# A change to a kernel

A Trainium2 kernel in raw Bass. Each change is traced through the code before it is run; then its result is given, and at the end why.

## The inputs

From the reference program:

~~~python
D_MODEL = 1024
BATCH = 1
SEQ = 512
DEPTH = 2
HEAD_DIM = 64
GROUP_HEADS = 4
GROUP_WIDTH = GROUP_HEADS * HEAD_DIM
N_MIXERS = 4
MIX_WIDTH = N_MIXERS * GROUP_WIDTH
DIFF_HALF = HEAD_DIM // 2
MLSTM_CHUNK = 64
MLSTM_CONV = 4
HGRN_KEY = 64
HGRN_CHUNK = 16
NSA_KV_DIM = HEAD_DIM
CMP_LEN = 32
CMP_STRIDE = 16
SEL_BLOCK = 64
SEL_TOPK = 16
WINDOW = 512
Q_BLOCK = 128
N_GROUPS = 4
EXPERTS_PER_GROUP = 8
TOPK_IN_GROUP = 2
D_EXPERT = 256
EPS = 1e-6
NEG_INF = -1e30
LB_FLOOR = 1e-30
F32 = jnp.float32
IN_WIDTHS = (
    GROUP_WIDTH, GROUP_WIDTH, GROUP_WIDTH,
    GROUP_WIDTH, GROUP_WIDTH, GROUP_WIDTH, GROUP_HEADS, GROUP_HEADS, GROUP_WIDTH,
    GROUP_HEADS * HGRN_KEY, GROUP_HEADS * HGRN_KEY, GROUP_WIDTH, GROUP_WIDTH,
    GROUP_WIDTH, 6 * NSA_KV_DIM, 3 * GROUP_HEADS,
)
IN_COLS = sum(IN_WIDTHS)
kernel_name = "hymba_style_diffattn_mlstm_hgrn2_nsa_hmoe"
~~~

The reference program's inputs, by name, type and shape:

~~~text
x: float32 [1, 512, 1024]
norm_mix: float32 [2, 1024]
norm_ffn: float32 [2, 1024]
w_in: float32 [2, 1024, 3476]
w_out: float32 [2, 1024, 1024]
diff_q_gain: float32 [2, 32]
diff_k_gain: float32 [2, 32]
diff_lambda: float32 [2, 4, 32]
diff_sub_gain: float32 [2, 4, 64]
mlstm_conv: float32 [2, 4, 512]
mlstm_gate_bias: float32 [2, 2, 4]
mlstm_out_gain: float32 [2, 4, 64]
hgrn_lower_bounds: float32 [2, 256]
hgrn_out_gain: float32 [2, 4, 64]
nsa_cmp_pos: float32 [2, 2, 32, 64]
nsa_cmp_w1: float32 [2, 2, 2048, 64]
nsa_cmp_w2: float32 [2, 2, 64, 64]
nsa_q_gain: float32 [2, 64]
nsa_k_gain: float32 [2, 3, 64]
nsa_out_gain: float32 [2, 4, 64]
moe_w_group: float32 [2, 1024, 4]
moe_b_group: float32 [2, 4]
moe_w_expert: float32 [2, 1024, 32]
moe_b_expert: float32 [2, 32]
moe_w_gate: float32 [2, 4, 8, 1024, 256]
moe_w_up: float32 [2, 4, 8, 1024, 256]
moe_w_down: float32 [2, 4, 8, 256, 1024]
~~~

## The kernel

This version passes the check below. Parts that the changes do not touch are left out, as marked.

~~~python
import math
from contextlib import ExitStack
import numpy as np
import concourse.bass as bass
from concourse import mybir
F32 = mybir.dt.float32
I32 = mybir.dt.int32
ALU = mybir.AluOpType
ACT = mybir.ActivationFunctionType
AX = mybir.AxisListType
LAYERS, SEQ, DIM = 2, 512, 1024
P = 128
NC = SEQ // P
KD = DIM // P
HEADS, HD = 4, 64
GW = HEADS * HD
HALF = HD // 2
IN_COLS = 3476
EPS = 1e-6
NEG = -1e30
CMP_LEN, CMP_STRIDE = 32, 16
NCMP = (SEQ - CMP_LEN) // CMP_STRIDE + 1
EXPERTS, GROUPS, PER_GROUP, FF = 32, 4, 8, 256
HB = 32
NB = SEQ // HB
LEVELS = 5
LN_SPLIT = 2.0 ** 50
AQ, AK, AV, BV, BI, BF, BO, CI, CG, DQ, KS, VS, KW, VW, DG, PW = (
    0, 256, 512, 768, 1024, 1028, 1032, 1288, 1544, 1800, 2056, 2120, 2184, 2248, 2312, 2324)
W_IN = [(0, 512), (2824, 384), (3208, 268), (512, 256), (768, 512), (1800, 512), (1280, 260), (1540, 260),
        (2312, 512)]
PROJ = [
# ... lines 33 to 42 left out
LOADS = len(W_IN) + 2
R_DQ, R_DK, R_NQ, R_NK, R_OG, R_BG, R_BE, R_LAM, RW = 0, 32, 64, 128, 320, 1344, 1348, 1380, 1508
C_NM, C_NF, C_CONV, C_POS, C_LB, C_GB, CW = 0, 8, 16, 32, 64, 68, 70
K_ID, K_LVL, K_CAUS, K_CMPB, K_CMPV, K_SEG, K_IOTA, KW_ALL = (
    0, 128, 896, 1024, 1520, 1644, 2156, 2164)
MAPS = []
# ... lines 49 to 54 left out
ITERS = [(m, c) for m in range(len(MAPS)) for c in range(NC)]
ST = 1200
MOE_UNROLL = 2
MOE_TILES = 12 * MOE_UNROLL
MOE_TURNS = EXPERTS // MOE_UNROLL
WOFF = [0, 512, 896, 1152]
ROOTS = 5
# ... lines 62 to 71 left out
def psum_plan():
    at, n = {}, 0
    def add(key):
        nonlocal n
        at[key] = n
        n += 1
    for l in range(LAYERS):
# ... lines 79 to 100 left out
        for kind, i in attention_order():
# ... lines 102 to 129 left out
        at[(l, "moe")] = n
        n += MOE_TILES * MOE_TURNS
    return at
class Steps:
    def __init__(self, eng, own):
        self.eng, self.own, self.n = eng, own, {}
    def count(self, ins, sem):
        ins.then_inc(sem, 1)
        self.n[id(sem)] = self.n.get(id(sem), 0) + 1
        return self.n[id(sem)]
    def then(self, ins, sem=None):
        sem = self.own if sem is None else sem
        self.eng.wait_ge(sem, self.count(ins, sem))
def build(nc, d, out):
    ctx = ExitStack()
    with ctx:
        def sb(name, shape, dt=F32):
            return ctx.enter_context(nc.sbuf_tensor(name, shape, dt))
        def sem(name):
            return ctx.enter_context(nc.semaphore(name))
        X = sb("X", [P, NC, DIM])
        hT = sb("hT", [P, KD, SEQ])
        K = sb("K", [P, KW_ALL])
        R = sb("R", [P, RW])
        C = sb("C", [P, CW])
        M = sb("area", [P, 39008])
        st = sb("stats", [P, ST])
        def area(a, shape):
            n = int(np.prod(shape))
            v = M[:, a:a + n]
            if len(shape) == 2:
                v = v.rearrange("p (a b) -> p a b", a=shape[0])
            if len(shape) == 3:
                v = v.rearrange("p (a b c) -> p a b c", a=shape[0], b=shape[1])
            return v
        tok = area(0, [NC, DIM])
        Pn = area(4096, [NC, PW])
        wring = area(13392, [2, KD, 512])
        bias = area(21584, [8, 512])
        QKT = area(25680, [8, SEQ])
# ... lines 170 to 181 left out
        WT = area(25680, [2, 1280])
        D = area(28240, [2, SEQ])
        E = area(35932, [2, SEQ])
# ... lines 185 to 191 left out
        A = area(31836, [HEADS, SEQ])
        St = area(21584, [2, 16, P])
        ering = area(0, [2, 6144])
        h2n = area(24576, [NC, DIM])
        actT = area(28672, [2, 2, SEQ])
        sil = area(30720, [2, SEQ])
        wr = area(31744, [KD, 36])
        rt = area(32100, [NC, 36])
        ident = K[:, K_ID:K_ID + P]
        caus = K[:, K_CAUS:K_CAUS + P]
        psum = [ctx.enter_context(nc.psum_tensor(f"bank{i}", [P, 512], F32)) for i in range(8)]
        at = psum_plan()
        at_st = [0]
        def small(*shape):
            n = int(np.prod(shape))
            v = st[:, at_st[0]:at_st[0] + n]
            at_st[0] += n
            if len(shape) == 2:
                v = v.rearrange("p (a b) -> p a b", a=shape[0])
            if len(shape) == 3:
                v = v.rearrange("p (a b c) -> p a b c", a=shape[0], b=shape[1])
            return v
# ... lines 214 to 223 left out
        rbest, rsecond, rmark, gprob, rx1 = (small(NC) for _ in range(5))
        ghot, rx0 = small(NC, GROUPS), small(NC, GROUPS)
        hot1, hot2, l8 = (small(NC, PER_GROUP) for _ in range(3))
        rx = (rx0, rx1)
        gate = small(NC, GROUPS, PER_GROUP)
        assert at_st[0] <= ST
        names = """h2_ready const_in x_in par_in w1_in bias_in wr_in out_done
# ... lines 231 to 234 left out
        full = [sem(f"bank_full{i}") for i in range(8)]
        free = [sem(f"bank_free{i}") for i in range(8)]
        w_in_sem = [sem(f"w_in{i}") for i in range(2)]
        e_in = [sem(f"expert_in{i}") for i in range(MOE_UNROLL)]
        def take(eng, key):
            n = at[key]
            if n >= 8:
                eng.wait_ge(free[n % 8], n // 8)
            return psum[n % 8]
        def filled(ins, key):
            ins.then_inc(full[at[key] % 8], 1)
        def ready(eng, key):
            n = at[key]
            eng.wait_ge(full[n % 8], n // 8 + 1)
            return psum[n % 8]
        def release(ins, key):
            ins.then_inc(free[at[key] % 8], 1)
        def copied(eng, key):
            n = at[key]
            eng.wait_ge(free[n % 8], n // 8 + 1)
        def experts_done(eng, l):
            n = at[(l, "moe")] + MOE_TILES - 1
            eng.wait_ge(free[n % 8], n // 8 + 1 + MOE_TILES // 8 * (MOE_TURNS - 1))
        def x_ready(eng, l):
            if l:
                experts_done(eng, l - 1)
            else:
                eng.wait_ge(s["x_in"], 16)
        PTILES = []
        for g, parts in enumerate(PROJ):
            for kind, a, n, what in parts:
                for c in range(NC if kind == "n" else 1):
                    PTILES.append((g, kind, a, n, what, c, what == "kv" or len(PTILES) % 2 == 1))
        def ptile(l, g, kind, what, c):
            return (l, "pn", g, c) if kind == "n" else (l, "pt", what)
        LAST_OF = {g: ptile(0, *[(t[0], t[1], t[4], t[5]) for t in PTILES if t[0] == g][-1])[1:]
# ... lines 271 to 275 left out
        block = ctx.enter_context(nc.Block())
        @block.sync
        def _(sp):
            sp.dma_start(X[:, :, :], d["x"].rearrange("(c p) n -> p c n", p=P)).then_inc(s["x_in"], 16)
            sp.dma_start(K[:, :], d["constants"]).then_inc(s["const_in"], 16)
            def load_expert(l, e, u):
                for n, name in enumerate(("moe_w_gate", "moe_w_up")):
                    sp.dma_start(ering[:, u, 2048 * n:2048 * n + 2048].rearrange("p (k f) -> p k f", k=KD),
                                 d[name][l, bass.ds(e, 1)].rearrange("e (k p) f -> p (e k) f", p=P)) \
                        .then_inc(e_in[u], 16)
                sp.dma_start(ering[:, u, 4096:6144].rearrange("p (k f) -> p k f", k=2),
                             d["moe_w_down"][l, bass.ds(e, 1)].rearrange("e (k p) f -> p (e k) f", p=P)) \
                    .then_inc(e_in[u], 16)
            for l in range(LAYERS):
                if l:
                    experts_done(sp, l - 1)
                sp.dma_start(R[:, :], d["rows"][l:l + 1, :].to_broadcast([P, RW])).then_inc(s["par_in"], 16)
                sp.dma_start(C[:, :], d["columns"][l]).then_inc(s["par_in"], 16)
                for n in range(LOADS):
                    j = l * LOADS + n
                    if n >= 2:
                        ready(sp, (l,) + LAST_OF[n - 2])
                    if n < len(W_IN):
                        a, w = W_IN[n]
                        src = d["w_in"][l, :, a:a + w].rearrange("(k p) n -> p k n", p=P)
                    else:
                        w = 512
                        a = 512 * (n - len(W_IN))
                        src = d["w_out"][l, :, a:a + w].rearrange("(k p) n -> p k n", p=P)
                    sp.dma_start(wring[:, j % 2, :, 0:w], src).then_inc(w_in_sem[j % 2], 16)
                    if n == 1:
                        for i in range(2):
                            sp.dma_start(w1[:, i], d["nsa_cmp_w1"][l, i].rearrange("(j p) m -> p j m", p=P)) \
                                .then_inc(s["w1_in"], 16)
                        sp.dma_start(w2[0:HD, :, :], d["nsa_cmp_w2"][l].rearrange("j k m -> k j m")) \
                            .then_inc(s["w1_in"], 16)
                        sp.dma_start(bias[:, :, :], d["alibi"].rearrange("p (n m) -> p n m", n=8)) \
                            .then_inc(s["bias_in"], 16)
                copied(sp, (l, "wo", NC - 1, 1))
                sp.dma_start(wr[:, :, 0:GROUPS], d["moe_w_group"][l].rearrange("(k p) n -> p k n", p=P)) \
                    .then_inc(s["wr_in"], 16)
                sp.dma_start(wr[:, :, GROUPS:], d["moe_w_expert"][l].rearrange("(k p) n -> p k n", p=P)) \
                    .then_inc(s["wr_in"], 16)
                base = at[(l, "moe")]
                for u in range(MOE_UNROLL):
                    load_expert(l, u, u)
                with sp.Fori(0, MOE_TURNS - 1) as turn:
                    for u in range(MOE_UNROLL):
                        n = base + 12 * u + 11
                        sp.wait_ge(full[n % 8], turn * (MOE_TILES // 8) + n // 8 + 1)
                        load_expert(l, turn * MOE_UNROLL + MOE_UNROLL + u, u)
            experts_done(sp, LAYERS - 1)
            sp.dma_start(out.rearrange("(c p) n -> p c n", p=P), X[:, :, :]).then_inc(s["out_done"], 16)
            sp.wait_ge(s["out_done"], 16)
        @block.tensor
        def _(pe):
            def to_channels(l, name, src):
                for k in range(KD):
                    t = take(pe, (l, name, k))
# ... lines 335 to 337 left out
            def loaded(j):
                pe.wait_ge(w_in_sem[j % 2], 16 * (j // 2 + 1))
# ... lines 340 to 496 left out
            def experts(l):
                base = at[(l, "moe")]
                per = MOE_TILES // 8
                with pe.Fori(0, MOE_TURNS) as turn:
                    for u in range(MOE_UNROLL):
                        w = ering[:, u, :]
                        pe.wait_ge(e_in[u], turn * 48 + 48 * (l * MOE_TURNS + 1))
                        for j in range(4):
                            n = base + 12 * u + j
                            pe.wait_ge(free[n % 8], turn * per + n // 8)
                            t = psum[n % 8]
                            fh, gu = j // 2, j % 2
                            for k in range(KD):
                                a = 2048 * gu + FF * k + P * fh
                                last = pe.matmul(t[:, :], w[:, a:a + P], hT[:, k, :],
                                                 start=(k == 0), stop=(k == KD - 1))
                            last.then_inc(full[n % 8], 1)
                        for j in (1, 3):
                            n = base + 12 * u + j
                            pe.wait_ge(free[n % 8], turn * per + n // 8 + 1)
                        for j in range(8):
                            n = base + 12 * u + 4 + j
                            pe.wait_ge(free[n % 8], turn * per + n // 8)
                            t = psum[n % 8]
                            c, dh = j // 2, j % 2
                            for k in range(2):
                                last = pe.matmul(t[:, :], actT[:, u, k, c * P:(c + 1) * P],
                                                 w[:, 4096 + 1024 * k + 512 * dh:4096 + 1024 * k + 512 * dh + 512],
                                                 start=(k == 0), stop=(k == 1))
                            last.then_inc(full[n % 8], 1)
            pe.wait_ge(s["const_in"], 16)
            for l in range(LAYERS):
                pe.wait_ge(s["h_ready"], l + 1)
# ... lines 530 to 559 left out
                for k in range(KD):
                    copied(pe, (l, "h2", k))
                pe.wait_ge(s["wr_in"], 32 * (l + 1))
                t = take(pe, (l, "rt"))
                for c in range(NC):
# ... lines 565 to 568 left out
                experts(l)
        @block.scalar
        def _(act):
# ... lines 572 to 575 left out
            def root(l, u, a):
                act.wait_ge(s["mean"], ROOTS * l + u + 1)
                act.activation(a, a, ACT.Sqrt).then_inc(s["root"], 1)
            def evens(l, name, col):
                for k in range(0, KD, 2):
                    t = ready(act, (l, name, k))
# ... lines 582 to 586 left out
            act.wait_ge(s["const_in"], 16)
            for l in range(LAYERS):
                x_ready(act, l)
                squares(l, tok)
                root(l, 0, ms[:, 0:NC])
                act.wait_ge(s["par_in"], 32 * (l + 1))
                evens(l, "ht", C_NM)
                for g, kind, a, n, what, c, vector in PTILES:
# ... lines 595 to 682 left out
                base = at[(l, "moe")]
                per = MOE_TILES // 8
                with act.Fori(0, MOE_TURNS) as turn:
                    for u in range(MOE_UNROLL):
                        for fh in range(2):
                            n = base + 12 * u + 2 * fh
                            p = n + 1 - 12
                            act.wait_ge(free[p % 8], turn * per + p // 8 + 1)
                            act.wait_ge(full[n % 8], turn * per + n // 8 + 1)
                            act.activation(sil[:, fh, :], psum[n % 8][:, :], ACT.Silu).then_inc(free[n % 8], 1)
        @block.vector
        def _(dve):
# ... lines 695 to 714 left out
            def mul(o, a, c):
                return dve.tensor_tensor(o, a, c, ALU.mult)
# ... lines 717 to 1013 left out
            def route(l):
                t = ready(dve, (l, "rt"))
                release(dve.tensor_tensor(rt[:, :, :], t[:, 0:36 * NC].rearrange("p (c n) -> p c n", c=NC),
                                          R[:, R_BG:R_BG + 36].rearrange("p (o n) -> p o n", o=1)
                                          .to_broadcast([P, NC, 36]), ALU.add), (l, "rt"))
                copied(dve, (l, "rt"))
                desc = K[:, K_IOTA:K_IOTA + PER_GROUP].rearrange("p (o n) -> p o n", o=1)
                def col(v, n):
                    return v.rearrange("p (c o) -> p c o", o=1).to_broadcast([P, NC, n])
                def first_best(v, n, best, hot):
                    then(dve.tensor_reduce(best, v, AX.X, ALU.max))
                    then(dve.tensor_tensor(hot, v, col(best, n), ALU.is_equal))
                    then(mul(hot, hot, desc[:, :, PER_GROUP - n:].to_broadcast([P, NC, n])))
                    then(dve.tensor_reduce(rmark, hot, AX.X, ALU.max))
                    then(dve.tensor_tensor(hot, hot, col(rmark, n), ALU.is_equal))
                first_best(rt[:, :, 0:GROUPS], GROUPS, rbest, ghot)
                dve.tensor_tensor(rx[0], rt[:, :, 0:GROUPS], col(rbest, GROUPS), ALU.subtract).then_inc(s["rt_x"], 1)
                dve.wait_ge(s["rt_e"], 2 * l + 1)
                then(dve.tensor_reduce(gprob, rx[0], AX.X, ALU.add))
                then(dve.reciprocal(gprob, gprob))
                gh4 = ghot.rearrange("p c (g o) -> p c g o", o=1).to_broadcast([P, NC, GROUPS, PER_GROUP])
                then(mul(gate[:, :, :, :], rt[:, :, GROUPS:].rearrange("p c (g e) -> p c g e", g=GROUPS), gh4))
                then(dve.tensor_reduce(l8, gate[:, :, :, :].rearrange("p c g e -> p c e g"), AX.X, ALU.add))
                first_best(l8, PER_GROUP, rbest, hot1)
                then(dve.scalar_tensor_tensor(l8, hot1, -3e38, l8, ALU.mult, ALU.add))
                first_best(l8, PER_GROUP, rsecond, hot2)
                dve.tensor_tensor(rx[1], rsecond, rbest, ALU.subtract).then_inc(s["rt_x"], 1)
                dve.wait_ge(s["rt_e"], 2 * l + 2)
                then(dve.tensor_scalar(rbest, rx[1], 1.0, None, ALU.add))
                then(dve.reciprocal(rbest, rbest))
                then(mul(gprob, gprob, rbest))
                then(mul(rx[1], rx[1], gprob))
                then(mul(hot1, hot1, col(gprob, PER_GROUP)))
                then(mul(hot2, hot2, col(rx[1], PER_GROUP)))
                then(dve.tensor_tensor(hot1, hot1, hot2, ALU.add))
                h4 = hot1.rearrange("p c (o e) -> p c o e", o=1).to_broadcast([P, NC, GROUPS, PER_GROUP])
                then(mul(gate[:, :, :, :], h4, gh4))
            def experts(l):
                base = at[(l, "moe")]
                per = MOE_TILES // 8
                G = gate[:, :, :, :].rearrange("p c g e -> p c (g e)")
                with dve.Fori(0, MOE_TURNS) as turn:
                    for u in range(MOE_UNROLL):
                        for fh in range(2):
                            n = base + 12 * u + 2 * fh
                            dve.wait_ge(free[n % 8], turn * per + n // 8 + 1)
                            dve.wait_ge(full[(n + 1) % 8], turn * per + (n + 1) // 8 + 1)
                            mul(actT[:, u, fh, :], sil[:, fh, :], psum[(n + 1) % 8][:, :]) \
                                .then_inc(free[(n + 1) % 8], 1)
                        for j in range(8):
                            n = base + 12 * u + 4 + j
                            c, dh = j // 2, j % 2
                            dve.wait_ge(full[n % 8], turn * per + n // 8 + 1)
                            x = X[:, c, 512 * dh:512 * dh + 512]
                            dve.scalar_tensor_tensor(x, psum[n % 8][:, :],
                                                     G[:, c, bass.ds(turn * MOE_UNROLL + u, 1)], x,
                                                     ALU.mult, ALU.add).then_inc(free[n % 8], 1)
            dve.wait_ge(s["const_in"], 16)
            for l in range(LAYERS):
                x_ready(dve, l)
                normalise(l, 0, tok, s["h_ready"])
                dve.wait_ge(s["par_in"], 32 * (l + 1))
                odds(l, "ht", C_NM)
                for g, kind, a, n, what, c, vector in PTILES:
# ... lines 1078 to 1111 left out
_NAMED = ["x", "w_in", "w_out", "nsa_cmp_w1", "nsa_cmp_w2", "moe_w_group", "moe_w_expert",
          "moe_w_gate", "moe_w_up", "moe_w_down"]
def _constants():
# ... lines 1115 to 1118 left out
    s_, t_ = p[:, None], p[None, :]
# ... lines 1120 to 1126 left out
    tokens = P * np.arange(NC)[None, :, None] + p[:, None, None]
# ... lines 1128 to 1135 left out
    d = (p[:, None] + (SEQ - P) - np.arange(SEQ)[None, :]).astype(np.float32)
# ... lines 1137 to 1151 left out
def kernel(**inputs):
# ... lines 1153 to 1162 left out
    d = {n: nc.dram_tensor(n, a.shape, mybir.dt.from_np(a.dtype), kind="ExternalInput").ap()
         for n, a in arrays.items()}
    out = nc.dram_tensor("out", (SEQ, DIM), F32, kind="ExternalOutput").ap()
# ... lines 1166 to 1169 left out
~~~

## The check

Each version is built for the chip and then run in the instruction-level simulator with its race detector on. The run must end, and the outputs must be finite and agree with the reference within bounds. A version can fail by a data race, a semaphore race, a deadlock, NaN or inf, wrong values, a read of memory that it has not written, or a refusal by the build. The simulator fills memory that was never written with NaN and refuses most reads of bytes that still belong to an earlier tile.

## Change 1, to the kernel above

~~~diff
--- before.py
+++ after.py
@@ -43,8 +43,10 @@
 LOADS = len(W_IN) + 2
 R_DQ, R_DK, R_NQ, R_NK, R_OG, R_BG, R_BE, R_LAM, RW = 0, 32, 64, 128, 320, 1344, 1348, 1380, 1508
 C_NM, C_NF, C_CONV, C_POS, C_LB, C_GB, CW = 0, 8, 16, 32, 64, 68, 70
-K_ID, K_LVL, K_CAUS, K_CMPB, K_CMPV, K_SEG, K_IOTA, KW_ALL = (
-    0, 128, 896, 1024, 1520, 1644, 2156, 2164)
+K_ID, K_LVL, K_CAUS, K_CMPB, K_CMPV, K_SEG, K_IOTA = (
+    0, 128, 896, 1024, 1520, 1644, 2156)
+K_SLOT, K_BLK, K_THR, K_UP, K_FOLD, K_T2, K_T4, K_HALF, K_OOB, KW_ALL = (
+    2164, 2292, 2344, 2352, 2480, 2544, 2552, 2560, 2561, 2562)
 MAPS = []
 for _h in range(HEADS):
     for _c in range(2):
@@ -53,10 +55,12 @@
     for _c in range(2):
         MAPS.append((4 + _h // 2, 6 + _c, 64 * (_h % 2), HD, (VS, VW)[_c], HEADS + _h, 12 + _h))
 ITERS = [(m, c) for m in range(len(MAPS)) for c in range(NC)]
-ST = 1200
-MOE_UNROLL = 2
-MOE_TILES = 12 * MOE_UNROLL
-MOE_TURNS = EXPERTS // MOE_UNROLL
+ST = 1560
+SLOTS = 64
+BLOCKS = 48
+TABW = BLOCKS + 4
+OUTSIDE = 8192
+PEEL = 4
 WOFF = [0, 512, 896, 1152]
 ROOTS = 5
 def attention_order():
@@ -127,8 +131,8 @@
         for k in range(KD):
             add((l, "h2", k))
         add((l, "rt"))
-        at[(l, "moe")] = n
-        n += MOE_TILES * MOE_TURNS
+        add((l, "rk"))
+        add((l, "rb"))
     return at
 class Steps:
     def __init__(self, eng, own):
@@ -191,14 +195,35 @@
         kn = area(30800, [2, NC, P])
         A = area(31836, [HEADS, SEQ])
         St = area(21584, [2, 16, P])
-        ering = area(0, [2, 6144])
-        h2n = area(24576, [NC, DIM])
-        actT = area(28672, [2, 2, SEQ])
-        sil = area(30720, [2, SEQ])
-        wr = area(31744, [KD, 36])
-        rt = area(32100, [NC, 36])
+        wgu = area(0, [2, KD, 2 * FF])
+        wdn = area(8192, [2, 2, DIM])
+        h2n = area(13392, [NC, DIM])
+        gi = area(21584, [TABW]).bitcast(I32)
+        si = area(21636, [TABW]).bitcast(I32)
+        ebt = area(21688, [TABW])[0:1, :].bitcast(I32)
+        hots = area(21744, [NC, 2 * EXPERTS])
+        hots8 = area(21744, [2 * NC, EXPERTS])
+        rk = area(22000, [NC + 1, EXPERTS])
+        nblk = area(22160, [EXPERTS])
+        bend = area(22192, [EXPERTS])
+        bst = area(22224, [EXPERTS])
+        selsum = area(22256, [NC, EXPERTS])
+        oslot = area(22384, [2 * NC, P])
+        oblk = area(23408, [2 * NC, 3, TABW])
+        tab = area(24656, [3, TABW])
+        rtmp = area(25680, [BLOCKS * EXPERTS])
+        yc = area(25680, [NC, 2 * DIM])
+        wr = area(33872, [KD, 36])
+        rt = area(34160, [NC, 36])
+        hg = area(34304, [2, 512])
+        hgT = area(35328, [2, 4, P])
+        au = area(36352, [2, 512])
+        ysb = area(37376, [2, 512])
+        sil = area(38400, [2, P])
+        actT = area(38656, [2, P])
         ident = K[:, K_ID:K_ID + P]
         caus = K[:, K_CAUS:K_CAUS + P]
+        index = sb("index", [P, 2, 2], I32)
         psum = [ctx.enter_context(nc.psum_tensor(f"bank{i}", [P, 512], F32)) for i in range(8)]
         at = psum_plan()
         at_st = [0]
@@ -226,16 +251,24 @@
         hot1, hot2, l8 = (small(NC, PER_GROUP) for _ in range(3))
         rx = (rx0, rx1)
         gate = small(NC, GROUPS, PER_GROUP)
+        rank, blk, quot = (small(2 * NC) for _ in range(3))
+        ebf = small(TABW)
+        oblk8 = small(2 * NC, EXPERTS)
         assert at_st[0] <= ST
-        names = """h2_ready const_in x_in par_in w1_in bias_in wr_in out_done
+        names = """h2_ready h2_out sel_ready ob_ready route_ready x_new const_in x_in par_in w1_in bias_in wr_in out_done
             act_own dve_own ss mean root h_ready kvs qkn_ready ck_n cs_x cs_e cs_p gsig exp_done
             lam_d lam_e conv_m silu_m gate_a gate_b gate_r en_d vm_ready md me w_ready
             lb_a lb_b hsig hF hln hx he hqk hst hq_in sq ysq y_ready rt_x rt_e""".split()
         s = {n: sem(n) for n in names}
         full = [sem(f"bank_full{i}") for i in range(8)]
         free = [sem(f"bank_free{i}") for i in range(8)]
+        yc_in = [sem(f"yc_in{c}") for c in range(NC)]
         w_in_sem = [sem(f"w_in{i}") for i in range(2)]
-        e_in = [sem(f"expert_in{i}") for i in range(MOE_UNROLL)]
+        moe = [{n: sem(f"{n}_{l}") for n in """tr_full tr_copied au_full au_copied fold_full silu_done act_ready
+            y_full y_copied gather0 gather1 scatter0 scatter1 gu_in0 gu_in1 dn_in0 dn_in1 gather_index scatter_index""".split()}
+               for l in range(LAYERS)]
+        h_rows = nc.dram_tensor("h_rows", (2 * SEQ, 512), F32, kind="Internal").ap()
+        y_rows = nc.dram_tensor("y_rows", (4 * SEQ, 512), F32, kind="Internal").ap()
         def take(eng, key):
             n = at[key]
             if n >= 8:
@@ -252,14 +285,22 @@
         def copied(eng, key):
             n = at[key]
             eng.wait_ge(free[n % 8], n // 8 + 1)
-        def experts_done(eng, l):
-            n = at[(l, "moe")] + MOE_TILES - 1
-            eng.wait_ge(free[n % 8], n // 8 + 1 + MOE_TILES // 8 * (MOE_TURNS - 1))
         def x_ready(eng, l):
             if l:
-                experts_done(eng, l - 1)
+                eng.wait_ge(s["x_new"], l)
             else:
                 eng.wait_ge(s["x_in"], 16)
+        def pairs(eng, l):
+            eng.wait_ge(s["route_ready"], l + 1)
+            return eng.value_load(ebt[0:1, BLOCKS:BLOCKS + 1], min_val=7, max_val=BLOCKS // 2 - 1)
+        def gathered(e, u):
+            return 16 * (e // 2 + 1) if isinstance(e, int) else e * 8 + (16 - 8 * u)
+        def blocks(eng, last_pair, step):
+            for e in range(PEEL):
+                step(e, e % 2)
+            with eng.Fori(PEEL // 2, last_pair + 1) as turn:
+                for u in range(2):
+                    step(turn * 2 + u, u)
         PTILES = []
         for g, parts in enumerate(PROJ):
             for kind, a, n, what in parts:
@@ -278,31 +319,52 @@
         def _(sp):
             sp.dma_start(X[:, :, :], d["x"].rearrange("(c p) n -> p c n", p=P)).then_inc(s["x_in"], 16)
             sp.dma_start(K[:, :], d["constants"]).then_inc(s["const_in"], 16)
-            def load_expert(l, e, u):
-                for n, name in enumerate(("moe_w_gate", "moe_w_up")):
-                    sp.dma_start(ering[:, u, 2048 * n:2048 * n + 2048].rearrange("p (k f) -> p k f", k=KD),
-                                 d[name][l, bass.ds(e, 1)].rearrange("e (k p) f -> p (e k) f", p=P)) \
-                        .then_inc(e_in[u], 16)
-                sp.dma_start(ering[:, u, 4096:6144].rearrange("p (k f) -> p k f", k=2),
-                             d["moe_w_down"][l, bass.ds(e, 1)].rearrange("e (k p) f -> p (e k) f", p=P)) \
-                    .then_inc(e_in[u], 16)
+            def load_in(l, n):
+                j = l * LOADS + n
+                if n >= 2:
+                    ready(sp, (l,) + LAST_OF[n - 2])
+                if n < len(W_IN):
+                    a, w = W_IN[n]
+                    src = d["w_in"][l, :, a:a + w].rearrange("(k p) n -> p k n", p=P)
+                else:
+                    w = 512
+                    a = 512 * (n - len(W_IN))
+                    src = d["w_out"][l, :, a:a + w].rearrange("(k p) n -> p k n", p=P)
+                sp.dma_start(wring[:, j % 2, :, 0:w], src).then_inc(w_in_sem[j % 2], 16)
+            def load_experts(l):
+                m = moe[l]
+                last_pair = pairs(sp, l)
+                def step(e, u):
+                    x = sp.value_load(ebt[0:1, bass.ds(e, 1)], min_val=0, max_val=EXPERTS - 1)
+                    if not isinstance(e, int) or e >= 2:
+                        sp.wait_ge(m["au_full"], e - 1)
+                    for i, name in enumerate(("moe_w_gate", "moe_w_up")):
+                        sp.dma_start(wgu[:, u, :, FF * i:FF * (i + 1)],
+                                     d[name][l, bass.ds(x, 1)].rearrange("e (k p) f -> p (e k) f", p=P)) \
+                            .then_inc(m[f"gu_in{u}"], 16)
+                    if not isinstance(e, int) or e >= 2:
+                        sp.wait_ge(m["y_full"], e - 1)
+                    sp.dma_start(wdn[:, u, :, :],
+                                 d["moe_w_down"][l, bass.ds(x, 1)].rearrange("e (k p) f -> p (e k) f", p=P)) \
+                        .then_inc(m[f"dn_in{u}"], 16)
+                blocks(sp, last_pair, step)
+                if l + 1 < LAYERS:
+                    for i in range(2):
+                        load_in(l + 1, i)
+                for u in range(2):
+                    sp.wait_ge(m[f"scatter{u}"], last_pair * 16 + 16)
+                sp.wait_ge(m["y_full"], last_pair * 2 + 2)
+                for c in range(NC):
+                    sp.dma_start(yc[:, c, :], y_rows[4 * P * c:4 * P * (c + 1), :]
+                                 .rearrange("(p j) n -> p (j n)", j=4)).then_inc(yc_in[c], 16)
             for l in range(LAYERS):
                 if l:
-                    experts_done(sp, l - 1)
+                    sp.wait_ge(s["x_new"], l)
                 sp.dma_start(R[:, :], d["rows"][l:l + 1, :].to_broadcast([P, RW])).then_inc(s["par_in"], 16)
                 sp.dma_start(C[:, :], d["columns"][l]).then_inc(s["par_in"], 16)
                 for n in range(LOADS):
-                    j = l * LOADS + n
-                    if n >= 2:
-                        ready(sp, (l,) + LAST_OF[n - 2])
-                    if n < len(W_IN):
-                        a, w = W_IN[n]
-                        src = d["w_in"][l, :, a:a + w].rearrange("(k p) n -> p k n", p=P)
-                    else:
-                        w = 512
-                        a = 512 * (n - len(W_IN))
-                        src = d["w_out"][l, :, a:a + w].rearrange("(k p) n -> p k n", p=P)
-                    sp.dma_start(wring[:, j % 2, :, 0:w], src).then_inc(w_in_sem[j % 2], 16)
+                    if l == 0 or n >= 2:
+                        load_in(l, n)
                     if n == 1:
                         for i in range(2):
                             sp.dma_start(w1[:, i], d["nsa_cmp_w1"][l, i].rearrange("(j p) m -> p j m", p=P)) \
@@ -316,15 +378,11 @@
                     .then_inc(s["wr_in"], 16)
                 sp.dma_start(wr[:, :, GROUPS:], d["moe_w_expert"][l].rearrange("(k p) n -> p k n", p=P)) \
                     .then_inc(s["wr_in"], 16)
-                base = at[(l, "moe")]
-                for u in range(MOE_UNROLL):
-                    load_expert(l, u, u)
-                with sp.Fori(0, MOE_TURNS - 1) as turn:
-                    for u in range(MOE_UNROLL):
-                        n = base + 12 * u + 11
-                        sp.wait_ge(full[n % 8], turn * (MOE_TILES // 8) + n // 8 + 1)
-                        load_expert(l, turn * MOE_UNROLL + MOE_UNROLL + u, u)
-            experts_done(sp, LAYERS - 1)
+                sp.wait_ge(s["h2_ready"], l + 1)
+                sp.dma_start(h_rows.rearrange("(c p t) n -> p c (t n)", p=P, t=2), h2n[:, :, :]) \
+                    .then_inc(s["h2_out"], 16)
+                load_experts(l)
+            sp.wait_ge(s["x_new"], LAYERS)
             sp.dma_start(out.rearrange("(c p) n -> p c n", p=P), X[:, :, :]).then_inc(s["out_done"], 16)
             sp.wait_ge(s["out_done"], 16)
         @block.tensor
@@ -494,36 +552,80 @@
                                                  St[64 * o:64 * o + HD, hp, i, 64 * o:64 * o + HD],
                                                  start=False, stop=True, tile_position=(64 * o, j * HB))
                         filled(last, (l, "ho", c, o))
+            def route(l):
+                t = take(pe, (l, "rk"))
+                pe.wait_ge(s["sel_ready"], l + 1)
+                one = K[:, K_IOTA + PER_GROUP - 1:K_IOTA + PER_GROUP].to_broadcast([P, P])
+                for c in range(NC + 1):
+                    before = min(c, NC)
+                    for i in range(before):
+                        last = pe.matmul(t[:, EXPERTS * c:EXPERTS * (c + 1)], one, selsum[:, i, :],
+                                         start=(i == 0), stop=(c == NC and i == NC - 1))
+                    if c < NC:
+                        last = pe.matmul(t[:, EXPERTS * c:EXPERTS * (c + 1)], K[:, K_UP:K_UP + P], selsum[:, c, :],
+                                         start=(c == 0), stop=True)
+                filled(last, (l, "rk"))
+                t = take(pe, (l, "rb"))
+                pe.wait_ge(s["ob_ready"], l + 1)
+                for i in range(2 * NC):
+                    last = pe.matmul(t[:, 0:3 * TABW], oslot[:, i, :],
+                                     oblk[:, i, :, :].rearrange("p a b -> p (a b)"),
+                                     start=(i == 0), stop=(i == 2 * NC - 1))
+                filled(last, (l, "rb"))
             def experts(l):
-                base = at[(l, "moe")]
-                per = MOE_TILES // 8
-                with pe.Fori(0, MOE_TURNS) as turn:
-                    for u in range(MOE_UNROLL):
-                        w = ering[:, u, :]
-                        pe.wait_ge(e_in[u], turn * 48 + 48 * (l * MOE_TURNS + 1))
-                        for j in range(4):
-                            n = base + 12 * u + j
-                            pe.wait_ge(free[n % 8], turn * per + n // 8)
-                            t = psum[n % 8]
-                            fh, gu = j // 2, j % 2
-                            for k in range(KD):
-                                a = 2048 * gu + FF * k + P * fh
-                                last = pe.matmul(t[:, :], w[:, a:a + P], hT[:, k, :],
-                                                 start=(k == 0), stop=(k == KD - 1))
-                            last.then_inc(full[n % 8], 1)
-                        for j in (1, 3):
-                            n = base + 12 * u + j
-                            pe.wait_ge(free[n % 8], turn * per + n // 8 + 1)
-                        for j in range(8):
-                            n = base + 12 * u + 4 + j
-                            pe.wait_ge(free[n % 8], turn * per + n // 8)
-                            t = psum[n % 8]
-                            c, dh = j // 2, j % 2
-                            for k in range(2):
-                                last = pe.matmul(t[:, :], actT[:, u, k, c * P:(c + 1) * P],
-                                                 w[:, 4096 + 1024 * k + 512 * dh:4096 + 1024 * k + 512 * dh + 512],
-                                                 start=(k == 0), stop=(k == 1))
-                            last.then_inc(full[n % 8], 1)
+                m = moe[l]
+                last_pair = pairs(pe, l)
+                for i in range(8):
+                    last = max(v for v in at.values() if v % 8 == i and v <= at[(l, "rb")])
+                    pe.wait_ge(free[i], last // 8 + 1)
+                def turn_tokens(e, u):
+                    half = e // 2 if isinstance(e, int) else None
+                    pe.wait_ge(m[f"gather{u}"], gathered(e, u))
+                    if not isinstance(e, int) or e >= 2:
+                        pe.wait_ge(m["tr_copied"], e - 1)
+                    for k in range(4):
+                        last = pe.transpose(psum[u][:, k * P:(k + 1) * P], hg[:, u, k * P:(k + 1) * P], ident)
+                    last.then_inc(m["tr_full"], 1)
+                def down(e, u):
+                    static = isinstance(e, int)
+                    pe.wait_ge(m["act_ready"], e + 1)
+                    pe.wait_ge(m[f"dn_in{u}"], gathered(e, u))
+                    if not static or e >= 2:
+                        pe.wait_ge(m["y_copied"], e - 1)
+                    for k in range(2):
+                        for j in range(2):
+                            last = pe.matmul(psum[6 + u][SLOTS * j:SLOTS * (j + 1), :],
+                                             actT[:, u, SLOTS * k:SLOTS * (k + 1)],
+                                             wdn[:, u, k, 512 * j:512 * (j + 1)], start=(k == 0), stop=(k == 1),
+                                             tile_position=(0, SLOTS * j))
+                    last.then_inc(m["y_full"], 1)
+                def step(e, u):
+                    static = isinstance(e, int)
+                    pe.wait_ge(m["tr_copied"], e + 1)
+                    pe.wait_ge(m[f"gu_in{u}"], gathered(e, u) * 2)
+                    if not static or e >= 2:
+                        pe.wait_ge(m["au_copied"], e - 1)
+                    for k in range(4):
+                        for j in range(2):
+                            last = pe.matmul(psum[2 + u][SLOTS * j:SLOTS * (j + 1), :],
+                                             hgT[:, u, k, SLOTS * j:SLOTS * (j + 1)], wgu[:, u, 4 * j + k, :],
+                                             start=(k == 0), stop=(k == 3), tile_position=(0, SLOTS * j))
+                    last.then_inc(m["au_full"], 1)
+                    turn_tokens(e + 1, 1 - u)
+                    if not static or e >= 1:
+                        down(e - 1, 1 - u)
+                    pe.wait_ge(m["au_copied"], e + 1)
+                    if not static or e >= 2:
+                        pe.wait_ge(m["act_ready"], e - 1)
+                    for k in range(4):
+                        last = pe.matmul(psum[4 + u][:, SLOTS * k:SLOTS * (k + 1)], au[:, u, k * P:(k + 1) * P],
+                                         K[:, K_FOLD:K_FOLD + SLOTS], start=True, stop=True)
+                    last.then_inc(m["fold_full"], 1)
+                turn_tokens(0, 0)
+                blocks(pe, last_pair, step)
+                pe.wait_ge(m["gather1"], last_pair * 16 + 32)
+                pe.wait_ge(m["gather_index"], last_pair * 2 + 5)
+                down(last_pair * 2 + 1, 1)
             pe.wait_ge(s["const_in"], 16)
             for l in range(LAYERS):
                 pe.wait_ge(s["h_ready"], l + 1)
@@ -566,7 +668,42 @@
                         last = pe.matmul(t[:, 36 * c:36 * c + 36], hT[:, k, c * P:(c + 1) * P], wr[:, k, :],
                                          start=(k == 0), stop=(k == KD - 1))
                 filled(last, (l, "rt"))
+                route(l)
                 experts(l)
+        @block.gpsimd
+        def _(pool):
+            last_h_row, last_y_row = pool.to_reg(2 * SEQ - 1), pool.to_reg(4 * SEQ - 1)
+            for l in range(LAYERS):
+                m = moe[l]
+                last_pair = pairs(pool, l)
+                pool.wait_ge(s["h2_out"], 16 * (l + 1))
+                def next_column(table, i, e, u, done, filled):
+                    if not isinstance(e, int) or e >= 1:
+                        pool.wait_ge(m[f"{done}{1 - u}"], gathered(e - 1, 1 - u))
+                    pool.wait_ge(m[filled], e + 1)
+                    pool.tensor_copy(index[:, i, 1 - u:2 - u], table[:, bass.ds(e + 1, 1)]).then_inc(m[filled], 1)
+                def gather(e, u):
+                    if not isinstance(e, int) or e >= 2:
+                        pool.wait_ge(m["tr_full"], e - 1)
+                    next_column(gi, 0, e, u, "gather", "gather_index")
+                    pool.indirect_dma_start(
+                        out=hg[:, u, :], out_offset=None, in_=h_rows,
+                        in_offset=bass.IndirectOffsetOnAxis(ap=index[:, 0, u:u + 1], axis=0),
+                        bounds_check=last_h_row, oob_is_err=False).then_inc(m[f"gather{u}"], 16)
+                def step(e, u):
+                    gather(e + 2, u)
+                    pool.wait_ge(m["y_copied"], e + 1)
+                    next_column(si, 1, e, u, "scatter", "scatter_index")
+                    pool.indirect_dma_start(
+                        out=y_rows, out_offset=bass.IndirectOffsetOnAxis(ap=index[:, 1, u:u + 1], axis=0),
+                        in_=ysb[:, u, :], in_offset=None,
+                        bounds_check=last_y_row, oob_is_err=False).then_inc(m[f"scatter{u}"], 16)
+                for i, table in enumerate((gi, si)):
+                    pool.tensor_copy(index[:, i, 0:1], table[:, 0:1]) \
+                        .then_inc(m[("gather_index", "scatter_index")[i]], 1)
+                for e in range(2):
+                    gather(e, e)
+                blocks(pool, last_pair, step)
         @block.scalar
         def _(act):
             sc = Steps(act, s["act_own"])
@@ -584,6 +721,28 @@
                     else:
                         ins = act.activation(hT[:, k, :], t[:, :], ACT.Copy, scale=C[:, col + k:col + k + 1])
                     release(ins, (l, name, k))
+            def experts(l):
+                m = moe[l]
+                last_pair = pairs(act, l)
+                def outputs(e, u):
+                    act.wait_ge(m["y_full"], e + 1)
+                    if not isinstance(e, int) or e >= 2:
+                        act.wait_ge(m[f"scatter{u}"], gathered(e - 2, u))
+                    act.activation(ysb[:, u, :], psum[6 + u][:, :], ACT.Copy).then_inc(m["y_copied"], 1)
+                def step(e, u):
+                    static = isinstance(e, int)
+                    act.wait_ge(m["au_full"], e + 1)
+                    if not static or e >= 2:
+                        act.wait_ge(m["fold_full"], e - 1)
+                    act.activation(au[:, u, :], psum[2 + u][:, :], ACT.Copy).then_inc(m["au_copied"], 1)
+                    if not static or e >= 1:
+                        outputs(e - 1, 1 - u)
+                    act.wait_ge(m["fold_full"], e + 1)
+                    if not static or e >= 2:
+                        act.wait_ge(m["act_ready"], e - 1)
+                    act.activation(sil[:, u, :], psum[4 + u][:, 0:P], ACT.Silu).then_inc(m["silu_done"], 1)
+                blocks(act, last_pair, step)
+                outputs(last_pair * 2 + 1, 1)
             act.wait_ge(s["const_in"], 16)
             for l in range(LAYERS):
                 x_ready(act, l)
@@ -680,16 +839,7 @@
                     act.wait_ge(s["rt_x"], 2 * l + i + 1)
                     a = rx[i]
                     act.activation(a, a, ACT.Exp).then_inc(s["rt_e"], 1)
-                base = at[(l, "moe")]
-                per = MOE_TILES // 8
-                with act.Fori(0, MOE_TURNS) as turn:
-                    for u in range(MOE_UNROLL):
-                        for fh in range(2):
-                            n = base + 12 * u + 2 * fh
-                            p = n + 1 - 12
-                            act.wait_ge(free[p % 8], turn * per + p // 8 + 1)
-                            act.wait_ge(full[n % 8], turn * per + n // 8 + 1)
-                            act.activation(sil[:, fh, :], psum[n % 8][:, :], ACT.Silu).then_inc(free[n % 8], 1)
+                experts(l)
         @block.vector
         def _(dve):
             sv = Steps(dve, s["dve_own"])
@@ -1043,31 +1193,95 @@
                 then(dve.reciprocal(rbest, rbest))
                 then(mul(gprob, gprob, rbest))
                 then(mul(rx[1], rx[1], gprob))
-                then(mul(hot1, hot1, col(gprob, PER_GROUP)))
-                then(mul(hot2, hot2, col(rx[1], PER_GROUP)))
-                then(dve.tensor_tensor(hot1, hot1, hot2, ALU.add))
-                h4 = hot1.rearrange("p c (o e) -> p c o e", o=1).to_broadcast([P, NC, GROUPS, PER_GROUP])
-                then(mul(gate[:, :, :, :], h4, gh4))
+                for i, hot in enumerate((hot1, hot2)):
+                    last = mul(hots[:, :, EXPERTS * i:EXPERTS * (i + 1)].rearrange("p c (g e) -> p c g e", g=GROUPS),
+                               hot.rearrange("p c (o e) -> p c o e", o=1).to_broadcast([P, NC, GROUPS, PER_GROUP]),
+                               gh4)
+                then(last)
+                dve.tensor_tensor(selsum[:, :, :], hots[:, :, 0:EXPERTS], hots[:, :, EXPERTS:], ALU.add) \
+                    .then_inc(s["sel_ready"], 1)
+                t = ready(dve, (l, "rk"))
+                release(dve.tensor_copy(rk[:, :, :].rearrange("p a b -> p (a b)"), t[:, 0:(NC + 1) * EXPERTS]),
+                        (l, "rk"))
+                copied(dve, (l, "rk"))
+                thr = K[:, K_THR:K_THR + 8].rearrange("p (o n) -> p o n", o=1)
+                def up(v, n):
+                    return v.rearrange("p (a o) -> p a o", o=1).to_broadcast([v.shape[0], v.shape[1], n])
+                cmp = rtmp[:, 0:8 * EXPERTS].rearrange("p (a b) -> p a b", b=8)
+                then(dve.tensor_tensor(cmp, up(rk[:, NC, :], 8), thr.to_broadcast([P, EXPERTS, 8]), ALU.is_gt))
+                then(dve.tensor_reduce(nblk, cmp, AX.X, ALU.add))
+                then(dve.tensor_tensor_scan(bend, K[:, K_IOTA + PER_GROUP - 1:K_IOTA + PER_GROUP]
+                                            .to_broadcast([P, EXPERTS]), nblk, 0.0, ALU.mult, ALU.add))
+                then(dve.tensor_tensor(bst, bend, nblk, ALU.subtract))
+                for i in range(2):
+                    last = mul(oslot[:, i::2, 0:EXPERTS], hots8[:, i::2, :], rk[:, 0:NC, :])
+                mul(oblk8, hots8[:, :, :], bst.rearrange("p (o e) -> p o e", o=1).to_broadcast([P, 2 * NC, EXPERTS]))
+                then(dve.memset(hg[:, :, :], 0.0))
+                dve.tensor_reduce(rank, oslot[:, :, 0:EXPERTS], AX.X, ALU.add)
+                then(dve.tensor_reduce(blk, oblk8, AX.X, ALU.add))
+                c8 = rtmp[:, 0:64].rearrange("p (a b) -> p a b", b=8)
+                then(dve.tensor_tensor(c8, up(rank, 8), thr.to_broadcast([P, 8, 8]), ALU.is_ge))
+                then(dve.tensor_reduce(quot, c8, AX.X, ALU.add))
+                then(dve.tensor_tensor(blk, blk, quot, ALU.add))
+                dve.tensor_scalar(blk, blk, -1.0, None, ALU.add)
+                then(dve.tensor_scalar(quot, quot, -float(SLOTS), float(SLOTS), ALU.mult, ALU.add))
+                then(dve.tensor_tensor(rank, rank, quot, ALU.add))
+                dve.tensor_tensor(oslot[:, :, :], K[:, K_SLOT:K_SLOT + P].rearrange("p (o n) -> p o n", o=1)
+                                  .to_broadcast([P, 8, P]), up(rank, P), ALU.is_equal)
+                then(dve.tensor_tensor(oblk[:, :, 2, :], K[:, K_BLK:K_BLK + TABW].rearrange("p (o n) -> p o n", o=1)
+                                       .to_broadcast([P, 8, TABW]), up(blk, TABW), ALU.is_equal))
+                mul(oblk[:, :, 0, :], oblk[:, :, 2, :], up(K[:, K_T2:K_T2 + 8], TABW))
+                mul(oblk[:, :, 1, :], oblk[:, :, 2, :], up(K[:, K_T4:K_T4 + 8], TABW)).then_inc(s["ob_ready"], 1)
+                eb = rtmp[0:1, :].rearrange("p (b e) -> p b e", e=EXPERTS)
+                be = bend[0:1, :]
+                then(dve.tensor_tensor(eb, be.rearrange("p (o e) -> p o e", o=1).to_broadcast([1, BLOCKS, EXPERTS]),
+                                       up(K[0:1, K_BLK:K_BLK + BLOCKS], EXPERTS), ALU.is_le))
+                then(dve.tensor_reduce(ebf[0:1, 0:BLOCKS], eb, AX.X, ALU.add))
+                then(dve.tensor_scalar(ebf[0:1, 0:BLOCKS], ebf[0:1, 0:BLOCKS], float(EXPERTS - 1), None, ALU.min))
+                then(dve.tensor_tensor(rtmp[0:1, 0:BLOCKS // 2 - 1], be[:, EXPERTS - 1:].to_broadcast([1, BLOCKS // 2 - 1]),
+                                       K[0:1, K_BLK + 2:K_BLK + BLOCKS:2], ALU.is_gt))
+                then(dve.tensor_reduce(ebf[0:1, BLOCKS:BLOCKS + 1], rtmp[0:1, 0:BLOCKS // 2 - 1], AX.X, ALU.add))
+                dve.tensor_copy(ebt[0:1, 0:BLOCKS + 1], ebf[0:1, 0:BLOCKS + 1])
+                t = ready(dve, (l, "rb"))
+                release(dve.tensor_copy(tab[:, :, :].rearrange("p a b -> p (a b)"), t[:, 0:3 * TABW]), (l, "rb"))
+                copied(dve, (l, "rb"))
+                then(dve.tensor_scalar(tab[:, 2, :], tab[:, 2, :], -1.0, 1.0, ALU.mult, ALU.add))
+                then(dve.tensor_scalar(tab[:, 2, :], tab[:, 2, :], K[:, K_OOB:K_OOB + 1],
+                                       K[:, K_HALF:K_HALF + 1], ALU.mult, ALU.add))
+                for i in range(2):
+                    last = dve.tensor_tensor(tab[:, i, :], tab[:, i, :], tab[:, 2, :], ALU.add)
+                then(last)
+                dve.tensor_copy(gi, tab[:, 0, :])
+                dve.tensor_copy(si, tab[:, 1, :]).then_inc(s["route_ready"], 1)
             def experts(l):
-                base = at[(l, "moe")]
-                per = MOE_TILES // 8
-                G = gate[:, :, :, :].rearrange("p c g e -> p c (g e)")
-                with dve.Fori(0, MOE_TURNS) as turn:
-                    for u in range(MOE_UNROLL):
-                        for fh in range(2):
-                            n = base + 12 * u + 2 * fh
-                            dve.wait_ge(free[n % 8], turn * per + n // 8 + 1)
-                            dve.wait_ge(full[(n + 1) % 8], turn * per + (n + 1) // 8 + 1)
-                            mul(actT[:, u, fh, :], sil[:, fh, :], psum[(n + 1) % 8][:, :]) \
-                                .then_inc(free[(n + 1) % 8], 1)
-                        for j in range(8):
-                            n = base + 12 * u + 4 + j
-                            c, dh = j // 2, j % 2
-                            dve.wait_ge(full[n % 8], turn * per + n // 8 + 1)
-                            x = X[:, c, 512 * dh:512 * dh + 512]
-                            dve.scalar_tensor_tensor(x, psum[n % 8][:, :],
-                                                     G[:, c, bass.ds(turn * MOE_UNROLL + u, 1)], x,
-                                                     ALU.mult, ALU.add).then_inc(free[n % 8], 1)
+                m = moe[l]
+                last_pair = pairs(dve, l)
+                gain = C[:, C_NF:C_NF + KD].rearrange("p (j k o) -> p k j o", j=2, o=1) \
+                    .to_broadcast([P, 4, 2, SLOTS])
+                def tokens(e, u):
+                    static = isinstance(e, int)
+                    dve.wait_ge(m["tr_full"], e + 1)
+                    if not static or e >= 2:
+                        dve.wait_ge(m["au_full"], e - 1)
+                    mul(hgT[:, u].rearrange("p k (j n) -> p k j n", j=2),
+                        psum[u][:, :].rearrange("p (k j n) -> p k j n", k=4, j=2), gain) \
+                        .then_inc(m["tr_copied"], 1)
+                def step(e, u):
+                    tokens(e + 1, 1 - u)
+                    dve.wait_ge(m["silu_done"], e + 1)
+                    if not isinstance(e, int) or e >= 2:
+                        dve.wait_ge(m["y_full"], e - 1)
+                    mul(actT[:, u, :], sil[:, u, :], psum[4 + u][:, P:2 * P]).then_inc(m["act_ready"], 1)
+                tokens(0, 0)
+                blocks(dve, last_pair, step)
+                for c in range(NC):
+                    dve.wait_ge(yc_in[c], 16 * (l + 1))
+                    for j, w in enumerate((gprob, rx[1])):
+                        ins = dve.scalar_tensor_tensor(X[:, c, :], yc[:, c, DIM * j:DIM * (j + 1)], w[:, c:c + 1],
+                                                       X[:, c, :], ALU.mult, ALU.add)
+                        if j == 0:
+                            then(ins)
+                ins.then_inc(s["x_new"], 1)
             dve.wait_ge(s["const_in"], 16)
             for l in range(LAYERS):
                 x_ready(dve, l)
@@ -1133,6 +1347,16 @@
     k[:, K_CMPV:K_CMPV + NC * NCMP] = v.reshape(P, -1)
     k[:, K_SEG:K_SEG + SEQ] = np.arange(SEQ) % HB != 0
     k[:, K_IOTA:K_IOTA + PER_GROUP] = np.arange(PER_GROUP, 0, -1)
+    k[:, K_SLOT:K_SLOT + P] = np.arange(P) % SLOTS
+    k[:, K_BLK:K_BLK + TABW] = np.arange(TABW)
+    k[:, K_THR:K_THR + 8] = SLOTS * np.arange(8)
+    k[:, K_UP:K_UP + P] = s_ < t_
+    k[:, K_FOLD:K_FOLD + SLOTS] = s_ % SLOTS == np.arange(SLOTS)[None, :]
+    token = P * (np.arange(2 * NC) // 2)[None, :] + s_
+    k[:, K_T2:K_T2 + 2 * NC] = 2 * token
+    k[:, K_T4:K_T4 + 2 * NC] = 4 * token + 2 * (np.arange(2 * NC) % 2)[None, :]
+    k[:, K_HALF] = p // SLOTS
+    k[:, K_OOB] = OUTSIDE + p
     d = (p[:, None] + (SEQ - P) - np.arange(SEQ)[None, :]).astype(np.float32)
     al = np.stack([np.where(d >= 0, -sl * d, np.float32(NEG)) for sl in np.concatenate([diff, nsa])], 1)
     return k, al.reshape(P, -1).astype(np.float32)
~~~

### Trace

1. Hunks in order.
- Constants: `K` grows to 2562 columns; `ST` 1560, `SLOTS` 64, `BLOCKS` 48, `TABW` 52, `PEEL` 4.
- `psum_plan`: "moe" tiles replaced by keys "rk", "rb".
- Area: `wgu` 0–8192, `wdn` 8192–12288, `h2n` 13392–17488, routing tables 21584–24812, `rtmp`/`yc` from 25680, `wr` 33872, `rt` 34160, `hg` 34304 to `actT` 38656–38912; new `index`.
- New smalls, semaphores `yc_in`, `moe[l]`; DRAM `h_rows`, `y_rows`.
- Helpers `x_ready` (now `x_new`), `pairs`, `gathered`, `blocks`.
- SP: `load_in`, `load_experts`, `h_rows` store, `yc` loads.
- PE: `route`; `experts` on banks 0–7.
- New GpSimd block: gather and scatter.
- ACT and DVE `experts`; DVE `route` builds `gi`, `si`, `ebt`.
- `_constants` fills the new columns.

2. Space, bytes per partition: X 16384, hT 16384, K 10248, R 6032, C 280, M 156032, st 6240, index 16, `scratch` 512; total 212128. The Trainium skill, "SBUF — State Buffer", gives about 208 KiB usable after the descriptor scratch; under 1 KiB remains. The smalls grow by 24+52+256 = 332 while `ST` grows by 360. `actT` ends at 38912 ≤ 39008. Semaphores: 38 for `moe`, 4 `yc_in`, about 75 others, under the 256 on the core, of which some are reserved.

3. Early prefetch. `load_in(l + 1, i)` writes `wring` 13392–21584, over `h2n`, right after SP's `blocks`. Is `h2n` still read? Its readers are the `h_rows` store and PE's "h2" transposes. SP's steps wait `au_full`, which needs `tr_copied`, `tr_full`, `gather`, and Pool's `pool.wait_ge(s["h2_out"], ...)`; the transposes precede "rt" and `route_ready`. Closed. The writer of `h2n` and the increment of `h2_ready` are left out. `h2n` on `wring` follows DVE's own reads of the "wo" tiles, which `copied(sp, (l, "wo", NC - 1, 1))` names as released tiles.

4. `wr` at 33872 loads after `copied(sp, (l, "wo", NC - 1, 1))`, as before. `yc` ends at 25680+8192 = 33872, touching nothing of `wr`; `rtmp` is last used before `route_ready`, which SP waits for in `pairs`.

5. `gathered`: static u=0, e=2 gives 32; dynamic e=4: 32+16 = 48 = 16·3; e=5, u=1: 40+8 = 48. They agree. In `down(e - 1, 1 - u)` with e=4: gathered(3,1) = 24+8 = 32, the second `dn_in1` load. `outputs` uses gathered(e−2,u): e=5 gives 32, scatter 3. Correct.

6. Block count. `last_pair` counts b in 2,4,…,46 with total > b, which is ceil(total/2)−1. 1024 assignments at 64 per block give total ≥ 16, so `last_pair` ≥ 7; total ≤ 16+32 = 48, so ≤ 23. With N = 2·`last_pair`+2 blocks, `ebt` is read at e ≤ 47, `gi` at column e+3 ≤ 50 < 52. `ebt` columns 0–48 are written by `dve.tensor_copy(ebt[0:1, 0:BLOCKS + 1], ...)`, `ebf` columns 0–47 and 48 before it.

7. "rk" accumulation. c=0: one matmul, start. c=1: `one`×selsum0 with start, then `K_UP`×selsum1 without. Does the second start damage c=0? The Trainium skill, "PSUM — Partial Sum Buffer", says a start clears bits, not data, and groups here are sequential, so finished columns survive. Slot: rank 0 gives quot 1, block `bst`, slot 0+64−64 = 0; rank 64 gives quot 2, block `bst`+1, slot 0.

8. Interleaved groups in `step` and `down`: j=0 writes partitions 0–63, j=1 writes 64–127 of one bank. The same page makes groups in different quadrants independent; both use row tile 0. The fold matmuls each start and stop on disjoint columns. Values: partition 64j+s gathers row 2·token+j; after transposition chunk k, half j is dims 512j+128k+p, matching `wgu[:, u, 4 * j + k, :]` and `gain`. Fold columns 0–127 are gate, 128–255 up. Scatter row 4·token+2·choice+j matches `yc[:, c, DIM * j:...]`. All 2048 rows are written once.

9. Empty slots: the index is 8192+p+half, over both bounds, skipped by `oob_is_err=False`. `hg` keeps finite data, first from `then(dve.memset(hg[:, :, :], 0.0))`, ordered before the gathers through `route_ready`.

10. Unwaited DVE instructions in `route`. The `oslot` and `oblk8` products precede the waited memset; `rank` precedes the waited `blk` reduce; `blk − 1` precedes the waited `quot` op; the new `oslot` precedes the waited `oblk[:, :, 2, :]` op; `ebt` and `gi` precede the `route_ready` increment. Every dependent read has a waited later DVE instruction in between; the Trainium skill, "VectorE: DVE Perf Modes", records that a semaphore or one intervening op removes the stale read. The same holds for `X` chunks 0–2 under the single `x_new` increment.

11. Pool index columns. gather(0): waits `gather_index` ≥ 1 (column 0 landed), copies column 1 (count 2), gathers from column 0. gather(1): waits `gather0` ≥ 16 before overwriting column 0, waits index ≥ 2. At that wait, increment 3 is not yet issued, so the count is unambiguous. The scatter side mirrors this. `ysb` reuse waits `scatter{u}`; `hg` reuse waits `tr_full` ≥ e−1, transpose e−2.

12. DMA semaphore reuse. `gu_in{u}` for block e issues after `au_full` ≥ e−1, which follows PE's wait on block e−2's load; `dn_in` likewise via `y_full`; gather e follows `tr_full`; scatter e follows `y_copied` ≥ e+1, after ACT's wait on scatter e−2. No two waits share loads in flight.

13. Deadlock, e=0..2. SP's `wdn` load 2 needs `y_full` ≥ 1, from down(0) in PE step 1, needing only loads 0 and 1. PE step 1 needs gather 2 (Pool step 0, `tr_full` ≥ 1, met). Pool then waits `y_copied` ≥ 1; PE step 2's gather 3 is issued after that, and down(0) lies before it. DVE tokens(2) needs `tr_full` ≥ 3, given in PE step 1 ahead of down(0), which needs `act_ready` ≥ 1 from DVE step 0. No cycle.

14. Tail. Gathers 0..N+1 are issued, each preceded by a copy: 1+N+2 = 2·`last_pair`+5, the PE wait. `gather1` totals 16·(N/2+1) = 16·`last_pair`+32. Gather N is awaited by `turn_tokens(N)`. Gather N+1 reuses `hg[:, 1]` after `tr_full` ≥ N. The last `scatter_index` copy (count N+1) is never waited on; it reads `si` and writes `index[:, 1, 0:1]`, which layer 1's first copy rewrites. Pool issues scatter N−1 after it without waiting for its completion, so a strict detector could object; the Trainium skill does not say how such a trailing copy is judged.

15. Banks. Entry: PE waits all eight `free` counts. Bank 4+u is read by ACT, then DVE after `silu_done`. Exit: transpose N into bank 0 is read by DVE tokens(N) before `x_new`; the next layer's PE work waits `h_ready`, later on DVE. ACT's last read of bank 7 precedes scatter N−1, which SP awaits before `yc`.

16. Weighing. No traced wait is short and the indices agree. Remaining risk: the trailing `scatter_index` copy, the orders of step 10 that rest on DVE order, and the dynamic slices. The riskiest new access is the `y_rows` read into `yc`, closed by `sp.wait_ge(m[f"scatter{u}"], last_pair * 16 + 16)`. The forecast is a pass.

Verdict before the run: it passes the check (chance of passing: 62 in 100).

### Result

The version failed with a data race.

~~~text
RaceCondition: Single-core race (core 0)
WRITE(area) without proper synchronization with prior op READ(area) which is Pool instruction #145, but this WRITE is only synchronized with Pool instructions through #143. The current op is SDMA packets on HWDGE queue of SP (qSPDynamicHW) engines 0,1,2,3,4,5,6,7,8,9,10,11,12,13,14,15 (#135 on engine 0).
Prior Instruction I-4909 :  PL TensorCopy out=[dt.int32@index_set+2:[[4, 128], [1, 1]]] in=[dt.int32@area_set:R[Pool_tmp_4914][[39008, 128], [1, 1]]]  update:S[scatter_index_0]++1
Current Instruction I-247 :  SP DMACopy out=[dt.float32@area_set+21584:[[39008, 128], [1, 4096]]] in=[dt.float32@alibi_set:[[4096, 128], [1, 4096]]] queue=qSPDynamicHW mode=Copy oob_is_err=True cce_op=AluOpType.bypass single_packet=False ant_dge_precooked=True  update:S[bias_in]+=16
~~~

## Trying a fix

Step 14 found it: Pool #145 is the last `scatter_index_0` copy, reading `si` at 21636, and nothing waits for it. SP's `bias` load, 4096 columns from 21584, overwrites `si`, ordered only through Pool #143. SP must wait for count 2·`last_pair`+3 before `yc`.

~~~diff
--- before.py
+++ after.py
@@ -355,4 +355,5 @@
                     sp.wait_ge(m[f"scatter{u}"], last_pair * 16 + 16)
                 sp.wait_ge(m["y_full"], last_pair * 2 + 2)
+                sp.wait_ge(m["scatter_index"], last_pair * 2 + 3)
                 for c in range(NC):
                     sp.dma_start(yc[:, c, :], y_rows[4 * P * c:4 * P * (c + 1), :]
~~~

One copy before the blocks and one in each of 2·`last_pair`+2 steps give exactly 2·`last_pair`+3, so the wait is met and no increment follows it. SP's own later loads, and through `yc_in` and `x_new` all layer 1 work, then follow the copy. The last `gi` copy is already covered by PE's `gather_index` wait. The copy depends on nothing SP does afterwards, so no cycle arises. The remaining risk is a second fault in layer 1 that this one hid. Chance of passing: 83 in 100.

The patched version passed the check.

The run confirms that the one wait closes the race, untried on a chip. It cures the fault with a real edge and gives up no part of the change. "SP must wait" before `yc` is too strong: a wait right before the `bias` load would also order the reported pair. "all layer 1 work" is false: SP issues `load_in(l + 1, i)` before the new wait. Step 14 named the copy, not the `bias` load.

## Why change 1 failed

By the message's rule, a write needs a semaphore path from every earlier read of its bytes on another engine; a later scatter's completion gives none from the copy issued before it. The printed code before the change has no Pool block.

On a chip the racing value, column N of `si`, feeds no scatter, since layer 1 rewrites `index[:, 1, 0:1]` before use, so by the code only the checker objects; not run.

The trace in hindsight. Step 14 held the right instruction: "The last `scatter_index` copy (count N+1) is never waited on". It followed only the write side and left the matter at "a strict detector could object". It never asked who next writes the bytes of `si`. The printed areas show it: `bias = area(21584, [8, 512])` covers `si = area(21636, [TABW])`, and SP reloads `bias` at `n == 1` of layer 1. The asymmetry with PE's tail wait on `gather_index` pointed the same way. Step 16 then said "No traced wait is short" and ranked a missing edge as a residual risk. The index rewrite that step 14 named stays as it was on Pool; in the patched version it is ordered through SP's new wait, `x_new` and `route_ready`. Step 2's total, 212128 bytes, recounts correctly.

To carry over. When a software-pipelined loop leaves a trailing instruction whose increment nobody awaits, list every later writer of the bytes it reads, and every later reader or writer of the bytes it writes, aliases of a shared area in the next layer included. For a compute instruction such as the copy here, each of these on another engine or on another engine's DMA queue needs a semaphore path from its completion, by its own increment or by that of a later compute instruction or an explicit drain on its engine.
